# A change to a kernel

A Trainium2 kernel in raw Bass. Each change is traced through the code before it is run; then its result is given, and at the end why.

## The inputs

From the reference program:

~~~python
D_MODEL = 1024
BATCH = 1
SEQ = 256
DEPTH = 2
CHUNK = 64
N_META = 16
N_PAD = CHUNK - N_META
N_MIXERS = 2
RMS_EPS = 1e-6
L2_EPS = 1e-6
GDN_QK_HEADS = 8
GDN_V_HEADS = 16
GDN_HEAD_DIM = 128
GDN_CONV = 4
GDN_KEY_DIM = GDN_QK_HEADS * GDN_HEAD_DIM
GDN_VAL_DIM = GDN_V_HEADS * GDN_HEAD_DIM
GDN_QKV_DIM = 2 * GDN_KEY_DIM + GDN_VAL_DIM
GDN_IN = GDN_QKV_DIM + GDN_VAL_DIM + 2 * GDN_V_HEADS
ML_HEADS = 4
ML_QK_DIM = 128
ML_V_DIM = 256
ML_GATE_CAP = 15.0
ML_QK_TOT = ML_HEADS * ML_QK_DIM
ML_V_TOT = ML_HEADS * ML_V_DIM
ML_IN = 2 * ML_QK_TOT + 2 * ML_V_TOT + 2 * ML_HEADS
FFN_DIM = 2816
FFN_CONV = 3
N_GDN_LAYERS = (DEPTH + 1) // 2
N_ML_LAYERS = DEPTH // 2
DEPTH_2 = 1
MEM_LEN = 256
CHUNK_2 = 128
SG_GROUPS = 8
SG_GROUP_DIM = 64
SG_WIDTH = SG_GROUPS * SG_GROUP_DIM
MLA_HEADS = 8
MLA_NOPE = 64
MLA_ROPE = 32
MLA_V = 64
MLA_QK = MLA_NOPE + MLA_ROPE
MLA_Q_RANK = 384
MLA_KV_RANK = 256
MLA_WIDTH = MLA_HEADS * MLA_V
MEM_HEADS = 4
MEM_HEAD_DIM = 128
N_BRANCH = 3
def setup_inputs(seed=0):
    out = dict(first_inputs(seed))
    for name, value in second_inputs(seed + 1).items():
        if name != "x":
            out[name + "_2"] = value
    return out
def setup_inputs(seed=0):
    import zlib
    import numpy as np
    out = dict(_drawn_inputs(seed))
    spreads = {}
    factors = {'ffn_conv_b': 4.093,
     'ffn1_norm_2': 5.904,
     'mix_norm_2': 5.487,
     'b_gate_2': 8.0,
     'sg_ln_g_2': 22.352,
     'sg_ln_b_2': 47.763,
     'sg_b_2': 3.609,
     'mla_cq_norm_2': 8.0,
     'mla_ckv_norm_2': 8.0,
     'mla_q_norm_2': 8.0,
     'mla_k_norm_2': 8.0,
     'mem_norm_2': 8.0,
     'mem_q_norm_2': 8.0,
     'mem_k_norm_2': 8.0,
     'ffn2_norm_2': 6.057}
    for name, (base, spread) in spreads.items():
        noise = np.random.default_rng([zlib.crc32(name.encode()), seed]).standard_normal(out[name].shape)
        drawn = base * np.exp(spread * noise) if base else spread * noise
        out[name] = __import__('jax').numpy.asarray(drawn.astype(out[name].dtype))
    for name, factor in factors.items():
        out[name] = (out[name] * factor).astype(out[name].dtype)
    return out
~~~

## The kernel

This version passes the check below. Parts that the changes do not touch are left out, as marked.

~~~python
from contextlib import ExitStack
import numpy as np
import concourse.bass as bass
from concourse import mybir
F32 = mybir.dt.float32
F32R = mybir.dt.float32r
I32 = mybir.dt.int32
ALU = mybir.AluOpType
ACT = mybir.ActivationFunctionType
AX_X = mybir.AxisListType.X
P = 128
D = 1024
DB = D // P
SEQ = 256
META = 16
T = META + SEQ
TILES = [(0, META), (META, P), (META + P, P)]
HQ, HV = 8, 16
# ... lines 19 to 21 left out
MLA_H, NOPE, ROPE, QK = 8, 64, 32, 96
# ... lines 23 to 63 left out
        self.turn = SLOTS * per_product if parts < BANKS and per_product > 1 else SLOTS
def plan():
    out, slab, product, part = {}, 0, 0, 0
# ... lines 67 to 80 left out
PLAN, SLABS, STREAM_WORDS = plan()
# ... lines 82 to 89 left out
    at = 0
    for name, n in sizes:
        table[name] = (at, n)
# ... lines 93 to 114 left out
    def inc(self, ins, name, step=None):
        self.pos[name] = self.pos.get(name, 0) + 1
        if step is not None:
            key = (name, step)
            assert self.seen.get(key, self.pos[name]) == self.pos[name], key
            self.seen[key] = self.pos[name]
        self.seen[name] = max(self.seen.get(name, 0), self.pos[name])
        return ins.then_inc(self.sem(name), 1)
    def value(self, name, step, turn=0):
        per = self.counts.get(name, 1)
        at = per if step == "last" else self.counts.get((name, step), 1)
# ... lines 126 to 128 left out
    def at(self, name, step="last", turn=0):
        return self.sem(name), self.value(name, step, turn)
    def own(self, eng, name, turn=0):
# ... lines 132 to 134 left out
def program(nc, x_t, meta_t, mem_t, positions, stream, consts, params, sg_w_t, sg_bias, out_t, counts):
    with ExitStack() as ctx:
# ... lines 137 to 141 left out
        S = Steps(make_sem, counts)
# ... lines 143 to 159 left out
        ps = [ctx.enter_context(nc.psum_tensor(f"bank{i}", [P, 512], F32))[:, :] for i in range(8)]
        def cn(name, lo=0, n=None):
            at, size = CONST_COLS[name]
            return Cn[:, at + lo:at + lo + (size if n is None else n)]
# ... lines 164 to 166 left out
        def area(at, *shape, of=None):
            n = int(np.prod(shape))
            v = (work if of is None else of)[:, at:at + n]
            if len(shape) == 2:
                v = v.rearrange("p (a b) -> p a b", b=shape[1])
            if len(shape) == 3:
                v = v.rearrange("p (a b c) -> p a b c", b=shape[1], c=shape[2])
            return v
        ident, ones = cn("ident"), cn("ones")
# ... lines 176 to 180 left out
        class Unit:
            def __init__(self, ph, size, j, i, per_turn):
                self.j, self.ph = j, ph
                self.u = j if per_turn == 0 else i * per_turn + j
                self.at = j * size
                self.more = 0 if per_turn == 0 else i * (per_turn * size * ph.per_product)
                self.more4 = 0 if per_turn == 0 else i * (per_turn * size // BANKS)
            def ready(self, eng, m=0):
                later = 1 if self.ph.name in CROSSED and self.at + m == 0 else 0
                eng.wait_ge(product_done, self.more + (self.ph.part0 + (self.at + m + 1) * self.ph.per_product + later))
            def bank(self, m=0):
                return ps[(self.ph.product0 + self.at + m) % BANKS]
            def free(self, ins, m=0):
                return ins.then_inc(bank_free[(self.ph.product0 + self.at + m) % BANKS], 1)
            def was_read(self, eng, m=0, before=0):
                b = self.ph.product0 + self.at + m - before
                eng.wait_ge(bank_free[b % BANKS], self.more4 + (b // BANKS + 2))
# ... lines 198 to 217 left out
        def each_product(eng, name, size, body, table=None, turns=None, split=None, late=None, lag=0, between=None,
                         split_last=False, begin=None, end=None, tail=None):
# ... lines 220 to 282 left out
        def third_slab(eng, which, name):
            s = SPLIT_AT[PLAN[name].slab0] + SPLIT_SLOTS
            assert prepared[which] == s
            split_slab(eng, which, s)
# ... lines 287 to 293 stand in the diff
                nslab = ph.slab0 + j
                if ph.split:
                    done = SPLIT_AT[nslab] + 1
                    slot = (done - 1) % SPLIT_SLOTS
                    pe.wait_ge(lo_done, i * ph.turn + done if looped else done)
                else:
# ... lines 300 to 305 stand in the diff
                    begins, ends = part % ph.per_product == 0, part % ph.per_product == ph.per_product - 1
                    if begins:
# ... lines 308 to 351 left out
        A_HI, A_LO = (area(A_AT + i * DB * A_STEP, DB, A_STEP, of=work_r) for i in range(2))
        A2_HI, A2_LO = (area(A2_AT + i * DB * SEQ, DB, SEQ, of=work_r) for i in range(2))
        STEPS = 8
        def split_act(act, use, src, hi, blocks, n, ready=None):
# ... lines 356 to 377 left out
        def by_step(pe, use, per=1):
# ... lines 379 to 385 left out
        def square(act, k, src, n, kind="norm"):
# ... lines 387 to 389 left out
        def norm_act(act, use, src, blocks, n, width, ready=None, kind="norm", table=True):
# ... lines 391 to 426 left out
        def norm_pe(pe, use, blocks, n, kind="norm"):
# ... lines 428 to 432 left out
        def input_sum_pe(pe, use, k, n=SEQ):
# ... lines 434 to 438 left out
        def norm_dve(dve, use, n, src, gain, dst, blocks, add=None, kind="norm", after=None):
# ... lines 440 to 458 left out
        def rown_act(act, use, squares, n, rows, scale, eps, table=True):
            S.begin("rown_act")
            rown_squares(act, squares)
            if table:
                act.preload_act_table(ACT.Sqrt)
            act.wait_ge(*S.at("rown_pe", "sums", use))
            if use:
                act.wait_ge(*S.at("rown_dve", "rows", use - 1))
            S.inc(act.activation(rrow[0:rows, 1, 0:n], ps[5 if use == 3 else 4][0:rows, 0:n], ACT.Sqrt, bias=eps[0:rows, :], scale=scale), "rown_act", "root")
        def rown_dve(dve, use, n, rows):
            S.begin("rown_dve")
            dve.wait_ge(*S.at("rown_act", "root", use))
            S.inc(dve.reciprocal(rrow[0:rows, 0, 0:n], rrow[0:rows, 1, 0:n]), "rown_dve", "rows")
# ... lines 472 to 483 left out
        qkv = area(0, 32, T)
        raw_c = area(8704, 4, T + 3)
        conv_y = area(8704 + 4 * (T + 3), 4, T)
        rows_at = 8704 + 8 * T + 12
        R_BETA, R_G, R_EG, R_EGL, R_NBEG, R_X, R_Y, R_A, R_Z = range(9)
        row = [work[0:HV, rows_at + i * T:rows_at + (i + 1) * T] for i in range(8)] + [rrow[:, 1, :]]
# ... lines 490 to 500 stand in the diff
        names = ["vb", "free", "ktl", "A0T", "attn", "X", "XT", "vn"]
        def tile4(v):
            return v.rearrange("p (a b) -> p a b", b=P)
        buf = {2: {n: area(par0 + 512 * i, 4, P) for i, n in enumerate(names)},
# ... lines 505 to 508 left out
        below, level0, ident64 = in_half[:, 0:5, :], in_half[:, 5, :], in_half[:, 6, :]
        HALVES = (slice(0, 64), slice(64, P))
# ... lines 511 to 515 left out
        def halves_of(name):
            both = {c: buf[c][name].rearrange("p a b -> p (a b)").rearrange("p (i a b) -> p i a b", i=2, b=64) for c in (1, 2)}
            return [{c: both[c][:, i] for c in (1, 2)} for i in range(2)]
# ... lines 519 to 525 stand in the diff
        obc = area(8704, HV, T)
        osq = area(8704 + 16 * T, HV, T)
# ... lines 528 to 556 left out
        O_HI, O_LO = area(0, HV, T, of=work_r), area(8704 + 16 * T, HV, T, of=work_r)
# ... lines 558 to 609 left out
                    S.inc(dve.tensor_scalar(colv[0:n, c, q, :], src[:, q, :], sign, None, ALU.mult), "cols_dve")
                S.inc(dve.tensor_copy(colb[0:n, c, :], src[:, 3, :]), "cols_dve")
        CONV_AHEAD = 4
        at, n = PARAM_COLS["gdn_conv"]
        gdn_taps = Pm[:, at:at + n].rearrange("p (b t) -> p b t", t=4)
        def qkv_act(act):
            def project(un):
                act.wait_ge(*S.at("qkv_dve", turn=un.u))
                act.wait_ge(*S.at("qkv_act", turn=un.u))
# ... lines 619 to 624 stand in the diff
                S.inc(act.activation(qkv[:, un.u, :], conv_y[:, un.j % 4, :], ACT.Silu), "qkv_act", "silu")
                if 1 <= un.u <= 16:
                    act.wait_ge(*S.at("qkv_act", turn=un.u - 1 + CONV_AHEAD))
                    rown_squares(act, [(qkv[:, un.u - 1, :], sqh[:, un.u - 1, :])])
            def beside(slab):
                if slab == 1:
                    rows_beta_act(act)
                elif slab == 2:
                    rows_log_act(act)
# ... lines 634 to 642 stand in the diff
                S.begin("qkv_dve")
                un.was_read(dve)
                y, r = conv_y[:, un.j % 4, :], raw_c[:, un.j % 4, :]
                for t in (0, 1, 2):
# ... lines 647 to 652 stand in the diff
                elif slab == 6:
# ... lines 654 to 656 left out
                elif slab == 9:
                    S.own(dve, "cols_dve")
# ... lines 659 to 680 stand in the diff
        def bank(c, i):
            return ps[4 * (c % 2) + i]
        def two(v):
            return v.unsqueeze(2).broadcast_to([v.shape[0], v.shape[1], 2, v.shape[-1]])
        def by2(v):
            return v.rearrange("p (a b) n -> p a b n", b=2)
        def over(v, n):
            return v.unsqueeze(1).broadcast_to([v.shape[0], n, v.shape[-1]])
        def down(v, n):
            return v.unsqueeze(2).broadcast_to([v.shape[0], v.shape[1], n])
        def first_pool(pool):
            inc = lambda ins, step=None: S.inc(ins, "first_pool", step)
            pool.wait_ge(*S.at("rows_dve", "rows"))
            for q, src in ((1, row[R_BETA]), (2, row[R_G]), (3, row[R_EG])):
# ... lines 695 to 717 stand in the diff
            S.own(dve, "first_dve")
            S.inc(dve.tensor_tensor(c0["dec"], c0["dec"], down(colv[0:META, 0, 1, :], META), ALU.add), "first_dve", "diff")
        def first_decay_dve(dve):
            dve.wait_ge(*S.at("first_act", "dec"))
            S.inc(dve.tensor_tensor(c0["decb"], c0["dec"], bc0[0:META, 16:32, :], ALU.mult), "first_dve", "decb")
        def first_keys_dve(dve):
            dve.wait_ge(S.sem("first_rows_in"), 32)
            for u in (7, 15):
# ... lines 726 to 732 stand in the diff
            dve.wait_ge(*S.at("first_pe", "kq"))
            kk, kq = (ps[6][0:META, 128 * i:128 * (i + 1)].rearrange("p (a b) -> p a b", b=META) for i in range(2))
            inc(dve.tensor_tensor(by2(c0["A0T"]), two(kk), by2(c0["decb"]), ALU.mult))
            own()
            inc(dve.tensor_tensor(c0["Y"], c0["A0T"], over(lvl[0:META, 0, 0:META], HV), ALU.mult))
# ... lines 738 to 849 stand in the diff
        REST = slice(META, T)
# ... lines 851 to 858 stand in the diff
            return bank(1, 3) if c == 1 else bank(2, 1)
        def state(g, c):
            return St0[:, 4 * g:4 * g + 4, :] if c == 1 else St2
        def fetch_rows(pool, kind, g):
            lo, hi = ROWS[kind]
            if kind == "norm":
                dst = bc[:, lo:hi, :].rearrange("p (a b) t -> p a b t", b=2)
                src = on_all(scratch, g * (2 * T), (8 * T, 2), (T, 2), (1, T))
            else:
                dst, src = bc[:, lo:hi, REST], on_all(scratch, (4 * lo + 4 * g) * T + META, (T, 4), (1, SEQ))
            pool.dma_start(dst, src).then_inc(S.sem(f"{kind}_in"), 16)
        def ahead_pool(pool, g):
# ... lines 871 to 874 left out
            def next_rows(kind):
                if not last:
                    own()
# ... lines 878 to 883 stand in the diff
                t0, n = TILES[c]
# ... lines 885 to 890 stand in the diff
            for c in CHUNKS:
                t0, n = TILES[c]
                pool.wait_ge(*S.at("ahead_act", f"dec{c}", g))
                inc(pool.tensor_tensor(buf[c]["decb"], buf[c]["dec"], bc[:, 4:8, t0:t0 + n], ALU.mult), f"decb{c}")
                if c == 1:
                    inc(pool.tensor_tensor(qn[:, :, REST], qk[:, 0, g, :, REST], bc[:, 0:2, REST], ALU.mult), "qn")
            next_rows("norm")
# ... lines 898 to 903 stand in the diff
            arrived("eG")
            inc(pool.tensor_tensor(by2(qd[g % 2][:, :, REST]), two(qn[:, :, REST]), by2(bc[:, 12:16, REST]), ALU.mult), "qd")
# ... lines 906 to 908 left out
        def ahead_keys_dve(dve, g, c):
            if c == 1:
                S.begin("ahead_dve")
                dve.wait_ge(*S.at("ahead_pe", "kk", g))
# ... lines 913 to 919 stand in the diff
                S.begin("ahead_act")
            act.wait_ge(*S.at("ahead_pool", f"add{c}", g))
            for h in range(4):
                v = buf[c]["dec"][:, h, :]
                ins = act.activation(v, v, ACT.Exp, bias=colv[:, c, 1, 4 * g + h:4 * g + h + 1])
            S.inc(ins, "ahead_act", f"dec{c}")
        def ahead_x_act(act, g, c):
            act.wait_ge(*S.at("ahead_pe", f"X{c}", g))
            S.inc(act.activation(X64[c], packed(bank(c, 0)), ACT.Copy), "ahead_act", f"X{c}")
        def ahead_values_act(act, g, c):
            act.wait_ge(*S.at("ahead_pe", f"vtok{c}", g))
            for h in range(4):
                ins = act.activation(buf[c]["vb"][:, h, :], tile4(token_bank(c))[:, h, :], ACT.Copy, scale=colv[:, c, 0, 4 * g + h:4 * g + h + 1])
# ... lines 933 to 936 left out
        def by_halves(pe, out, left, right):
            for h in H4:
                for s in HALVES:
                    mm = pe.matmul(out[s, side(h)], left[s, h, :], right[s, h, :], start=True, stop=True)
            return mm
        id4 = ident64.unsqueeze(1).broadcast_to([P, 4, 64])
        def ahead_keys_pe(pe, g):
            S.begin("ahead_pe")
            pe.wait_ge(*S.at("ahead_pool", "kn", g))
            if g > 0:
                pe.wait_ge(*S.at("ahead_act", "vb2", g - 1))
            for c in CHUNKS:
# ... lines 949 to 955 stand in the diff
            if c == 2:
                pe.wait_ge(*S.at("ahead_dve", "A2", g))
            elif g > 0:
                pe.wait_ge(*S.at("scan_act", "vn1", g - 1))
            for h in H4:
                mm = pe.transpose(token_bank(c)[:, col(h)], qkv[:, 16 + 4 * g + h, t0:t0 + n], ident)
            S.inc(mm, "ahead_pe", f"vtok{c}")
        def ahead_scores_pe(pe, g, c):
            t0, n = TILES[c]
            pe.wait_ge(*S.at("ahead_pool", "qn", g))
            if g > 0:
                pe.wait_ge(*(S.at("scan_dve", "S", g - 1) if c == 1 else S.at("scan_act", "vn2", g - 1)))
            for h in range(2):
                k = kn[g % 2][:, h, t0:t0 + n]
                pe.matmul(score_bank(c)[:, col(h)], k, qn[:, h, t0:t0 + n], start=True, stop=True)
                mm = pe.transpose(score_bank(c)[:, col(2 + h)], k, ident)
            S.inc(mm, "ahead_pe", f"kq{c}")
        def ahead_x_pe(pe, g, c):
            pe.wait_ge(*S.at("ahead_pool", f"XT{c}", g))
            S.inc(by_halves(pe, bank(c, 0), XT64[c], id4), "ahead_pe", f"X{c}")
        def group_dve(dve, g, last):
            inc = lambda ins, step=None: S.inc(ins, "scan_dve", step)
            own = lambda: S.own(dve, "scan_dve", g)
            S.begin("scan_dve")
            cols = colv[:, :, :, :].rearrange("p c q (g h) -> p c q g h", h=4)
            def attn(c):
                dve.wait_ge(*S.at("ahead_pe", f"kq{c}", g))
                inc(dve.tensor_tensor(by2(buf[c]["attn"]), two(pair(score_bank(c), 0)), by2(buf[c]["dec"]), ALU.mult), f"attn{c}")
            def keys(c):
                inc(dve.tensor_tensor(by2(buf[c]["ktl"]), two(pair(score_bank(c), 1)), by2(down(cols[:, c, 2, g, :], P)), ALU.mult), f"ktl{c}")
# ... lines 986 to 990 left out
            def values(c, source):
                dve.wait_ge(*S.at("scan_pe", f"kS{c}", g))
                dve.wait_ge(*S.at("ahead_act", f"vb{c}", g))
                v = buf[c]["vb"]
                for h in H4:
                    inc(dve.scalar_tensor_tensor(out=v[:, h, :], in0=source[:, col(h)], scalar=colb[:, c, 4 * g + h:4 * g + h + 1], in1=v[:, h, :],
                                                 op0=ALU.mult, op1=ALU.add), f"R{c}.{h}")
# ... lines 998 to 1014 left out
                inc(dve.tensor_scalar(buf[c]["XT"][LOW, :, HIGH], packed(bank(c, 2))[LOW], -1.0, None, ALU.mult), f"XT{c}.{TOP}")
# ... lines 1016 to 1019 left out
            inc(dve.tensor_tensor(St2, St2, tile4(bank(1, 3)), ALU.add), "S")
# ... lines 1021 to 1025 left out
        def group_act(act, g, last):
# ... lines 1027 to 1030 left out
            for l in range(1, TOP):
                for c in CHUNKS:
                    act.wait_ge(*S.at("scan_pe", f"XT{c}.{l}", g))
                    if l < TOP - 1:
# ... lines 1035 to 1041 stand in the diff
                    ahead_exp(act, g + 1, l - 2)
            def new_values(c):
                act.wait_ge(*S.at("scan_pe", f"vn{c}", g))
                inc(act.activation(buf[c]["vn"], tile4(bank(c, 1)), ACT.Copy), f"vn{c}")
# ... lines 1046 to 1058 left out
        def group_pe(pe, g, last):
            inc = lambda ins, step=None: S.inc(ins, "scan_pe", step)
            S.begin("scan_pe")
            def by_x(c, l):
                if l == 1:
                    pe.wait_ge(*S.at("ahead_act", f"X{c}", g))
                inc(by_halves(pe, bank(c, 0), A64[c], X64[c]), f"Y{c}.{l}")
            def turned(c, l):
                if l == 1:
                    pe.wait_ge(*(S.at("ahead_act", "vb1", g) if c == 1 else S.at("scan_dve", "ktl2", g)))
                inc(by_halves(pe, bank(c, 1), X64[c], id4), f"XT{c}.{l}")
            def product(c, l):
                pe.wait_ge(*S.at("scan_dve", f"Y{c}.{l}", g))
                if l > 1:
# ... lines 1073 to 1078 stand in the diff
                pe.wait_ge(*(S.at("scan_dve", "ktl1", g) if c == 1 else S.at("scan_dve", "S", g)))
                for h in range(2):
# ... lines 1081 to 1083 left out
            def new_values(c):
                pe.wait_ge(*S.at("scan_dve", f"XT{c}.{TOP}", g))
# ... lines 1086 to 1089 left out
            def from_state(c):
                t0, n = TILES[c]
                pe.wait_ge(*S.at("ahead_pool", "qd", g))
                for h in H4:
                    pe.matmul(bank(c, 2)[:, col(h)], state(g, c)[:, h, :], qd[g % 2][:, h, t0:t0 + n], start=h == 0, stop=False)
            def from_chunk(c):
                pe.wait_ge(*S.at("scan_act", f"vn{c}", g))
# ... lines 1097 to 1144 left out
                ahead_scores_pe(pe, g + 1, 2)
        def scan_pool(pool):
# ... lines 1147 to 1178 stand in the diff
            eng.wait_ge(S.sem("group_out"), GROUPS + 1)
            eng.wait_ge(*S.at("scan_dve", turn=GROUPS - 1))
            eng.wait_ge(*S.at("ahead_pool", turn=GROUPS - 1))
        def gate_pool(pool):
            pool.wait_ge(*S.at("rown_dve", "rows", 1))
            pool.dma_start(scr_o, rrow[:, 0, :]).then_inc(S.sem("o_rows_out"), 16)
            pool.wait_ge(S.sem("o_rows_out"), 16)
            pool.dma_start(obc, on_all(scr_o, 0, (T, HV), (1, T))).then_inc(S.sem("o_rows_in"), 16)
# ... lines 1187 to 1617 left out
        def input_dve(dve, k, use, gain_of, n=SEQ):
# ... lines 1619 to 1624 left out
        def input_scale_dve(dve, use, n=SEQ):
# ... lines 1626 to 2057 left out
        A2 = lambda k: a[:, k, 0:SEQ]
# ... lines 2059 to 2212 left out
            dve.memset(rs[:, 0, 16:20], 0.0).then_inc(S.sem("qkv_act"), CONV_AHEAD)
# ... lines 2214 to 2222 left out
            dve.wait_ge(S.sem("qkv_act"), CONV_AHEAD)
# ... lines 2224 to 2321 left out
        def _(pe):
# ... lines 2323 to 2338 left out
            def idle_products(pe):
                for i in range(8):
# ... lines 2341 to 2347 stand in the diff
            stream_pe(pe, "gdn_z", a_parts(1, T), T)
            stream_pe(pe, "gdn_out", split_input(pe, O_HI, O_LO, T, by_step(pe, 2, per=2)), T)
            for layer in range(2):
                if layer:
                    stream_pe(pe, "ml_in", split_input(pe, A_HI, A_LO, T, gates_block), T, lead=1, after_block=lambda k: input_sum_pe(pe, 1, k, T),
                              between=lambda slab: ml_in_pe(pe, slab))
# ... lines 2354 to 2422 left out
        for at, src in places:
# ... lines 2424 to 2430 left out
    qkv = 2 * HQ * P + HV * P
# ... lines 2432 to 2469 left out
        at, n = CONST_COLS[name]
# ... lines 2471 to 2484 left out
    half = ROPE // 2
# ... lines 2486 to 2505 left out
        at, n = PARAM_COLS[name]
# ... lines 2507 to 2552 left out
~~~

## The check

Each version is built for the chip and then run in the instruction-level simulator with its race detector on. The run must end, and the outputs must be finite and agree with the reference within bounds. A version can fail by a data race, a semaphore race, a deadlock, NaN or inf, wrong values, a read of memory that it has not written, or a refusal by the build. The simulator fills memory that was never written with NaN and refuses most reads of bytes that still belong to an earlier tile.

## Change 1, to the kernel above

~~~diff
--- before.py
+++ after.py
@@ -287,7 +287,7 @@
             prepared[which] += 1
         def nothing(unit):
             pass
-        def stream_pe(pe, name, x, n, between=None, lead=0, after_block=None, after_lead=None):
+        def stream_pe(pe, name, x, n, between=None, lead=0, after_block=None, after_lead=None, inside=None):
             ph = PLAN[name]
             kb = ph.blocks // ph.parts
             def slab(j, i, looped):
@@ -300,6 +300,8 @@
                     arrived = 16 * (nslab // SLOTS + 1)
                     pe.wait_ge(weights_in[nslab % SLOTS], i * (4 * ph.turn) + arrived if looped else arrived)
                 for m in range(ph.parts):
+                    if inside is not None and m > 0:
+                        inside(j, m)
                     part = part_of(ph, j) if ph.parts == 1 else j * ph.parts + m
                     b = ph.product0 + part // ph.per_product
                     free = b // BANKS + 1
@@ -490,11 +492,11 @@
         sqh = area(8704 + 16 * T, 16, T)
         colv = sb("colv", [P, 3, 3, HV])
         colb = sb("colb", [P, 3, HV])
-        bc = area(8704, 16, T)
-        qn = area(8704 + 4352, 2, T)
-        kn = [area(8704 + 4896, 2, T), area(6144, 2, T, of=spare)]
-        qd = [area(8704 + 5440, 4, T), area(8704 + 6528, 4, T)]
-        St2 = area(8704 + 8128, 4, P)
+        bc = area(8704 + 16 * T, 16, T)
+        qn = area(8704, 2, T)
+        kn = [area(8704 + 544, 2, T), area(6144, 2, T, of=spare)]
+        qd = [area(8704 + 1088, 4, T), area(8704 + 2176, 4, T)]
+        St2 = area(8704 + 3264, 4, P)
         par0 = 8704 + 8704
         mixw = mix[:, :, :].rearrange("p a b -> p (a b)")
         sqw = sq[:, :, :].rearrange("p a b -> p (a b)")
@@ -519,7 +521,7 @@
         A64, Aoff = halves_of("A0T")
         Yc, XT64 = halves_of("Y")
         X64, _ = halves_of("X")
-        vb0, ktl0 = (area(par0 + 2048 * i, HV, P) for i in range(2))
+        vb0, ktl0 = area(rows_at + 4, HV, P), area(6144, HV, P, of=spare)
         c0 = {n: mixw[0:META, 256 * i:256 * (i + 1)].rearrange("p (a b) -> p a b", b=META)
               for i, n in enumerate(("dec", "decb", "A0T", "attn", "X", "XT", "Am", "Y"))}
         kn0, qn0 = (sqw[:, 1024 + 128 * i:1024 + 128 * (i + 1)].rearrange("p (a b) -> p a b", b=META) for i in range(2))
@@ -619,6 +621,10 @@
                 un.ready(act)
                 act.activation(raw_c[:, un.j % 4, 3:T + 3], un.bank()[:, 0:T], ACT.Copy)
                 un.free(act.activation(conv_y[:, un.j % 4, :], un.bank()[:, 0:T], ACT.Copy, scale=gdn_taps[:, un.u, 3:4]))
+                if un.u == 26:
+                    first_x_act(act)
+                if un.u in (27, 29, 31):
+                    first_y_act(act, (un.u - 25) // 2)
             def silu(un):
                 S.begin("qkv_act")
                 act.wait_ge(*S.at("qkv_dve", turn=un.u + CONV_AHEAD))
@@ -634,9 +640,8 @@
                 elif slab == 5:
                     rows_exp_act(act)
                 elif slab == 10:
+                    rown_act(act, 0, [], T, 16, cn("l2_scale")[0:16, :], cn("l2_eps"), table=False)
                     first_decay_act(act)
-                elif slab == 12:
-                    rown_act(act, 0, [], T, 16, cn("l2_scale")[0:16, :], cn("l2_eps"), table=False)
             each_product(act, "gdn_qkv", 1, project, split="hi", late=silu, lag=2, between=beside)
         def qkv_dve(dve):
             def body(un):
@@ -647,6 +652,16 @@
                     S.own(dve, "qkv_dve", un.u + CONV_AHEAD)
                     S.inc(dve.scalar_tensor_tensor(out=y, in0=r[:, t:t + T], scalar=gdn_taps[:, un.u, t:t + 1], in1=y,
                                                    op0=ALU.mult, op1=ALU.add), "qkv_dve")
+                if un.u == 20:
+                    rown_dve(dve, 0, T, 16)
+                elif un.u == 23:
+                    first_keys_dve(dve)
+                elif un.u == 24:
+                    first_inverse_dve(dve)
+                elif un.u in (28, 30):
+                    first_level_dve(dve, (un.u - 26) // 2)
+                elif un.u == 29:
+                    first_values_dve(dve, (0, 1))
             def beside(slab):
                 if slab == 3:
                     rows_sum_dve(dve)
@@ -659,22 +674,29 @@
                     first_diff_dve(dve)
                 elif slab == 11:
                     first_decay_dve(dve)
-                elif slab == 13:
-                    rown_dve(dve, 0, T, 16)
-                elif slab == 15:
-                    first_keys_dve(dve)
             each_product(dve, "gdn_qkv", 1, body, split="lo", between=beside)
-        def qkv_pe(pe, slab):
-            if slab == 7:
+        def qkv_pe(pe, u):
+            if u == 14:
                 rows_pe(pe)
-            if slab == 4:
+            if u == 6:
                 pe.wait_ge(consts_in, 16)
-            for k in (2 * slab - 8, 2 * slab - 7) if 4 <= slab < 12 else ():
+            for k in (u - 6, u - 5) if u % 2 == 0 and 6 <= u <= 20 else ():
                 pe.wait_ge(S.sem("rown_squares"), k + 1)
                 mm = pe.matmul(ps[4][0:16, 0:T], cn("row_of", 15 - k, 16), sqh[:, k, :], start=(k == 0), stop=(k == 15))
                 if k == 15:
                     S.begin("rown_pe")
                     S.inc(mm, "rown_pe", "sums")
+            if u == 25:
+                first_products_pe(pe)
+            elif u == 27:
+                first_x_pe(pe)
+            elif u in (28, 30):
+                first_y_pe(pe, (u - 26) // 2)
+            elif u in (29, 31):
+                first_xx_pe(pe, (u - 27) // 2)
+                if u == 29:
+                    first_tokens_pe(pe, 0, 4)
+                    first_tokens_pe(pe, 1, 5)
         L0, L1 = 4, 7
         TOP = L1 - 1
         lvl = cn("level").rearrange("p (l b) -> p l b", b=P)
@@ -695,23 +717,24 @@
                 pool.dma_start(scratch[16 * q:16 * q + 16, :], src).then_inc(S.sem("scan_rows_out"), 16)
             pool.wait_ge(S.sem("scan_rows_out"), 48)
             pool.dma_start(bc0[:, 16:64, :], on_all(scratch, 16 * T, (T, 48), (1, META))).then_inc(S.sem("first_rows_in"), 16)
+            pool.wait_ge(*S.at("rown_pe", "sums", 0))
+            for kind in ("G", "beta", "eG"):
+                fetch_rows(pool, kind, 0)
             pool.wait_ge(*S.at("rown_dve", "rows", 0))
             pool.dma_start(scratch[0:16, :], rrow[:, 0, :]).then_inc(S.sem("scan_rows_out"), 16)
             pool.wait_ge(S.sem("scan_rows_out"), 64)
             pool.dma_start(bc0[:, 0:16, :], on_all(scratch, 0, (T, 16), (1, META))).then_inc(S.sem("first_rows_in"), 16)
-            pool.wait_ge(*S.at("cols_dve"))
-            pool.wait_ge(*S.at("qkv_act", turn=31 + CONV_AHEAD))
-            for kind in ("G", "norm", "beta", "eG"):
-                fetch_rows(pool, kind, 0)
+            fetch_rows(pool, "norm", 0)
             for l in range(1, L0):
                 if l == 1:
                     pool.wait_ge(*S.at("first_dve", "XT0"))
                 else:
                     pool.wait_ge(*S.at("first_pe", f"Y{l - 1}"))
                 inc(pool.tensor_tensor(c0["Am"], c0["A0T"], over(lvl[0:META, l, 0:META], HV), ALU.mult), f"Am{l}")
+        def first_zeros_pool(pool):
             pool.wait_ge(*S.at("first_pe", "o"))
             for c in CHUNKS:
-                inc(pool.memset(buf[c]["XT"][:, :, LOW], 0.0))
+                S.inc(pool.memset(buf[c]["XT"][:, :, LOW], 0.0), "first_zeros")
         def first_diff_dve(dve):
             dve.wait_ge(S.sem("first_rows_in"), 16)
             S.inc(dve.tensor_tensor(c0["dec"], bc0[0:META, 32:48, :], over(cn("causal")[0:META, 0:META], HV), ALU.add), "first_dve")
@@ -726,7 +749,7 @@
                 dve.wait_ge(*S.at("qkv_act", turn=u + CONV_AHEAD))
             S.inc(dve.tensor_tensor(kn0, qkv[:, 8:16, 0:META], bc0[:, 8:16, :], ALU.mult), "first_dve")
             S.inc(dve.tensor_tensor(qn0, qkv[:, 0:8, 0:META], bc0[:, 0:8, :], ALU.mult), "first_dve", "kn")
-        def first_dve(dve):
+        def first_inverse_dve(dve):
             inc = lambda ins, step=None: S.inc(ins, "first_dve", step)
             own = lambda: S.own(dve, "first_dve")
             own()
@@ -738,112 +761,141 @@
             own()
             inc(dve.tensor_tensor(c0["XT"], over(ident[0:META, 0:META], HV), c0["Y"], ALU.subtract), "XT0")
             inc(dve.tensor_tensor(by2(c0["attn"]), two(kq), by2(c0["dec"]), ALU.mult), "attn")
-            def values(half):
-                dve.wait_ge(*S.at("first_pe", f"vtok{half}"))
-                for b in (2 * half, 2 * half + 1):
-                    inc(dve.tensor_tensor(vb0[0:META, 4 * b:4 * b + 4, :], tile4(ps[2 + b][0:META, :]),
-                                          down(colv[0:META, 0, 0, 4 * b:4 * b + 4], P), ALU.mult), "vb" if b == 3 else None)
-            for l in range(1, L0):
-                if l < L0 - 1:
-                    dve.wait_ge(*S.at("first_pe", f"XX{l}"))
-                    inc(dve.tensor_tensor(c0["X"], c0["X"], ps[7][0:META, 256:512].rearrange("p (a b) -> p a b", b=META), ALU.subtract))
-                dve.wait_ge(*S.at("first_pe", f"XXT{l}"))
-                inc(dve.tensor_tensor(c0["XT"], c0["XT"], ps[6][0:META, 256:512].rearrange("p (a b) -> p a b", b=META), ALU.subtract), f"XT{l}")
-                if l == 1:
-                    for b in range(2):
-                        kt = two(tile4(ps[b][0:META, :]))
-                        inc(dve.tensor_tensor(by2(ktl0[0:META, 8 * b:8 * b + 8, :]), kt, by2(down(colv[0:META, 0, 2, 8 * b:8 * b + 8], P)), ALU.mult),
-                            "ktl" if b else None)
-                    values(0)
-                elif l == 2:
-                    values(1)
+        def first_level_dve(dve, l):
+            inc = lambda ins, step=None: S.inc(ins, "first_dve", step)
+            if l < L0 - 1:
+                dve.wait_ge(*S.at("first_pe", f"XX{l}"))
+                inc(dve.tensor_tensor(c0["X"], c0["X"], ps[7][0:META, 256:512].rearrange("p (a b) -> p a b", b=META), ALU.subtract))
+            dve.wait_ge(*S.at("first_pe", f"XXT{l}"))
+            inc(dve.tensor_tensor(c0["XT"], c0["XT"], ps[6][0:META, 256:512].rearrange("p (a b) -> p a b", b=META), ALU.subtract), f"XT{l}")
+        FIRST_TOKENS = (4, 5, 2, 3)
+        def first_values_dve(dve, quarters):
+            for b in quarters:
+                dve.wait_ge(*S.at("first_pe", f"vtok{b}"))
+                S.inc(dve.tensor_tensor(vb0[0:META, 4 * b:4 * b + 4, :], tile4(ps[FIRST_TOKENS[b]][0:META, :]),
+                                        down(colv[0:META, 0, 0, 4 * b:4 * b + 4], P), ALU.mult), "first_dve", f"vb{b}")
+        def first_dve(dve):
+            inc = lambda ins, step=None: S.inc(ins, "first_dve", step)
+            first_level_dve(dve, L0 - 1)
+            first_values_dve(dve, (2, 3))
+            dve.wait_ge(*S.at("first_pe", "ktok"))
+            for b in range(2):
+                kt = two(tile4(ps[4 + b][0:META, :]))
+                inc(dve.tensor_tensor(by2(ktl0[0:META, 8 * b:8 * b + 8, :]), kt, by2(down(colv[0:META, 0, 2, 8 * b:8 * b + 8], P)), ALU.mult),
+                    f"ktl{b}")
+            for c in CHUNKS:
+                ahead_keys_dve(dve, 0, c)
             dve.wait_ge(*S.at("first_pe", "S"))
             for b in range(2):
                 inc(dve.tensor_copy(St0[:, 4 * b:4 * b + 4, :], tile4(ps[b])), "S" if b else None)
         def first_decay_act(act):
             act.wait_ge(*S.at("first_dve", "diff"))
             S.inc(act.activation(c0["dec"], c0["dec"], ACT.Exp), "first_act", "dec")
+        def first_x_act(act):
+            act.wait_ge(*S.at("first_pe", "X"))
+            S.inc(act.activation(c0["X"], ps[7][0:META, 256:512].rearrange("p (a b) -> p a b", b=META), ACT.Copy), "first_act", "X")
+        def first_y_act(act, l):
+            act.wait_ge(*S.at("first_pe", f"Y{l}"))
+            S.inc(act.activation(c0["Y"], ps[7][0:META, 0:256].rearrange("p (a b) -> p a b", b=META), ACT.Copy), "first_act", f"Y{l}")
         def first_act(act):
             inc = lambda ins, step=None: S.inc(ins, "first_act", step)
             act.wait_ge(*S.at("first_pe", "masks"))
-            inc(act.activation(below, ps[5][:, 0:320].rearrange("p (a b) -> p a b", b=64), ACT.Copy))
             for s in HALVES:
                 inc(act.activation(level0[s, :], lvl[s, 0, s], ACT.Copy))
-                inc(act.activation(ident64[s, :], ident[s, s], ACT.Copy), "masks" if s.start else None)
-            act.wait_ge(*S.at("first_pe", "X"))
-            inc(act.activation(c0["X"], ps[7][0:META, 256:512].rearrange("p (a b) -> p a b", b=META), ACT.Copy), "X")
-            for l in range(1, L0):
-                act.wait_ge(*S.at("first_pe", f"Y{l}"))
-                inc(act.activation(c0["Y"], ps[7][0:META, 0:256].rearrange("p (a b) -> p a b", b=META), ACT.Copy), f"Y{l}")
-            act.wait_ge(*S.at("first_pe", "vn"))
+                inc(act.activation(ident64[s, :], ident[s, s], ACT.Copy), "squares" if s.start else None)
+            for c in CHUNKS:
+                ahead_exp(act, 0, c)
             for b in range(4):
+                act.wait_ge(*S.at("first_pe", f"vn{b}"))
                 inc(act.activation(vb0[0:META, 4 * b:4 * b + 4, :], tile4(ps[2 + b][0:META, :]), ACT.Copy), "vn" if b == 3 else None)
+            inc(act.activation(below, ps[7][:, 0:320].rearrange("p (a b) -> p a b", b=64), ACT.Copy), "masks")
             act.wait_ge(*S.at("first_pe", "S"))
             for b in (2, 3):
                 inc(act.activation(St0[:, 4 * b:4 * b + 4, :], tile4(ps[b]), ACT.Copy), "S" if b == 3 else None)
+            for c in CHUNKS:
+                ahead_x_act(act, 0, c)
             act.wait_ge(*S.at("first_pe", "o"))
-            inc(act.activation(qkv[:, 16:32, 0:META], ps[6][:, 0:256].rearrange("p (a b) -> p a b", b=META), ACT.Copy), "o")
-        def first_pe(pe):
-            inc = lambda ins, step=None: S.inc(ins, "first_pe", step)
-            small = lambda b, half, h: ps[b][0:META, 256 * half + h * META:256 * half + (h + 1) * META]
-            for l in range(1, TOP):
-                for s in HALVES:
-                    mm = pe.matmul(ps[5][s, (l - 1) * 64:l * 64], lvl[s, l, s], ident[s, s], start=True, stop=True)
-            inc(mm, "masks")
+            inc(act.activation(qkv[:, 16:32, 0:META], ps[2][:, 0:256].rearrange("p (a b) -> p a b", b=META), ACT.Copy), "o")
+        def small(b, half, h):
+            return ps[b][0:META, 256 * half + h * META:256 * half + (h + 1) * META]
+        def first_products_pe(pe):
             pe.wait_ge(*S.at("first_dve", "kn"))
             for h in range(HQ):
                 pe.matmul(small(6, 0, h), kn0[:, h, :], kn0[:, h, :], start=True, stop=True)
                 mm = pe.matmul(small(6, 0, 8 + h), kn0[:, h, :], qn0[:, h, :], start=True, stop=True)
-            inc(mm, "kq")
-            def keys():
-                pe.wait_ge(*S.at("qkv_act", turn=31 + CONV_AHEAD))
-                for h in range(HQ):
-                    mm = pe.transpose(ps[h // 4][0:META, h % 4 * P:(h % 4 + 1) * P], kn0[:, h, :], ident)
-                inc(mm, "ktok")
-            def values(half):
-                for h in range(8 * half, 8 * half + 8):
-                    mm = pe.transpose(ps[2 + h // 4][0:META, h % 4 * P:(h % 4 + 1) * P], qkv[:, 16 + h, 0:META], ident)
-                inc(mm, f"vtok{half}")
+            S.inc(mm, "first_pe", "kq")
+        def first_x_pe(pe):
             pe.wait_ge(*S.at("first_dve", "XT0"))
             for h in range(HV):
                 mm = pe.transpose(small(7, 1, h), c0["XT"][:, h, :], ident[0:META, 0:META])
-            inc(mm, "X")
-            for l in range(1, L0):
-                pe.wait_ge(*S.at("first_pool", f"Am{l}"))
-                if l == 1:
-                    pe.wait_ge(*S.at("first_act", "X"))
-                pe.wait_ge(*S.at("first_dve", f"XT{l - 1}"))
+            S.inc(mm, "first_pe", "X")
+        def first_y_pe(pe, l):
+            pe.wait_ge(*S.at("first_pool", f"Am{l}"))
+            if l == 1:
+                pe.wait_ge(*S.at("first_act", "X"))
+            pe.wait_ge(*S.at("first_dve", f"XT{l - 1}"))
+            for h in range(HV):
+                mm = pe.matmul(small(7, 0, h), c0["Am"][:, h, :], c0["X"][:, h, :], start=True, stop=True)
+            S.inc(mm, "first_pe", f"Y{l}")
+        def first_xx_pe(pe, l):
+            pe.wait_ge(*S.at("first_act", f"Y{l}"))
+            if l < L0 - 1:
                 for h in range(HV):
-                    mm = pe.matmul(small(7, 0, h), c0["Am"][:, h, :], c0["X"][:, h, :], start=True, stop=True)
-                inc(mm, f"Y{l}")
-                if l == 1:
-                    keys()
-                elif l == 2:
-                    pe.wait_ge(*S.at("first_act", "masks"))
-                    values(1)
-                pe.wait_ge(*S.at("first_act", f"Y{l}"))
-                if l < L0 - 1:
-                    for h in range(HV):
-                        mm = pe.matmul(small(7, 1, h), c0["XT"][:, h, :], c0["Y"][:, h, :], start=True, stop=True)
-                    inc(mm, f"XX{l}")
-                if l == 1:
-                    pe.wait_ge(*S.at("first_dve", "attn"))
-                for h in range(HV):
-                    mm = pe.matmul(small(6, 1, h), c0["Y"][:, h, :], c0["XT"][:, h, :], start=True, stop=True)
-                inc(mm, f"XXT{l}")
-                if l == 1:
-                    values(0)
+                    mm = pe.matmul(small(7, 1, h), c0["XT"][:, h, :], c0["Y"][:, h, :], start=True, stop=True)
+                S.inc(mm, "first_pe", f"XX{l}")
+            if l == 1:
+                pe.wait_ge(*S.at("first_dve", "attn"))
+            for h in range(HV):
+                mm = pe.matmul(small(6, 1, h), c0["Y"][:, h, :], c0["XT"][:, h, :], start=True, stop=True)
+            S.inc(mm, "first_pe", f"XXT{l}")
+        def first_tokens_pe(pe, quarter, b):
+            pe.wait_ge(*S.at("qkv_act", turn=19 + 4 * quarter + CONV_AHEAD))
+            for h in range(4):
+                mm = pe.transpose(ps[b][0:META, h * P:(h + 1) * P], qkv[:, 16 + 4 * quarter + h, 0:META], ident)
+            S.inc(mm, "first_pe", f"vtok{quarter}")
+        def first_pe(pe):
+            inc = lambda ins, step=None: S.inc(ins, "first_pe", step)
+            of_qkv = lambda u: Unit(PLAN["gdn_qkv"], 1, u, 0, 0)
+            first_y_pe(pe, L0 - 1)
+            pe.wait_ge(*S.at("first_dve", "vb1"))
+            for h in range(HQ):
+                mm = pe.transpose(ps[4 + h // 4][0:META, h % 4 * P:(h % 4 + 1) * P], kn0[:, h, :], ident)
+            inc(mm, "ktok")
+            of_qkv(29).was_read(pe)
+            first_tokens_pe(pe, 2, 2)
+            first_xx_pe(pe, L0 - 1)
+            for l in range(1, TOP):
+                for s in HALVES:
+                    mm = pe.matmul(ps[7][s, (l - 1) * 64:l * 64], lvl[s, l, s], ident[s, s], start=True, stop=True)
+            inc(mm, "masks")
+            of_qkv(30).was_read(pe)
+            first_tokens_pe(pe, 3, 3)
+            of_qkv(31).was_read(pe)
+            ahead_keys_pe(pe, 0)
             pe.wait_ge(*S.at("first_dve", f"XT{L0 - 1}"))
             for h in range(HV):
+                if h % 4 == 0:
+                    pe.wait_ge(*S.at("first_dve", ("vb2", "vb3", "ktl0", "ktl1")[h // 4]))
                 mm = pe.matmul(ps[2 + h // 4][0:META, h % 4 * P:(h % 4 + 1) * P], c0["XT"][:, h, :], vb0[0:META, h, :], start=True, stop=True)
-            inc(mm, "vn")
+                if h % 4 == 3:
+                    inc(mm, f"vn{h // 4}")
+            pe.wait_ge(*S.at("ahead_dve", "A2", 0))
             pe.wait_ge(*S.at("first_act", "vn"))
             for h in range(HV):
                 mm = pe.matmul(ps[h // 4][:, h % 4 * P:(h % 4 + 1) * P], ktl0[0:META, h, :], vb0[0:META, h, :], start=True, stop=True)
             inc(mm, "S")
+            ahead_values_pe(pe, 0, 1)
+            pe.wait_ge(*S.at("first_act", "masks"))
+            ahead_scores_pe(pe, 0, 1)
+            ahead_x_pe(pe, 0, 1)
+            pe.wait_ge(*S.at("first_act", "S"))
+            ahead_values_pe(pe, 0, 2)
+            pe.wait_ge(*S.at("first_dve", "S"))
+            ahead_x_pe(pe, 0, 2)
             for h in range(HV):
-                mm = pe.matmul(ps[6][:, h * META:(h + 1) * META], vb0[0:META, h, :], c0["attn"][:, h, :], start=True, stop=True)
+                mm = pe.matmul(ps[2][:, h * META:(h + 1) * META], vb0[0:META, h, :], c0["attn"][:, h, :], start=True, stop=True)
             inc(mm, "o")
+            ahead_scores_pe(pe, 0, 2)
         CHUNKS = (1, 2)
         LOW, HIGH = HALVES
         GROUPS = 4
@@ -851,8 +903,8 @@
         ROWS = {"norm": (0, 4), "beta": (4, 8), "G": (8, 12), "eG": (12, 16)}
         pair = lambda v, i: tile4(v)[:, 2 * i:2 * i + 2, :]
         packed = lambda v: v[:, 0:4 * 64].rearrange("p (h n) -> p h n", n=64)
-        def kk_bank(c):
-            return bank(2, 3)[:, 256 * (c - 1):256 * c].rearrange("p (h n) -> p h n", n=P)
+        def kk_bank(c, g):
+            return (bank(2, 3) if g else ps[0])[:, 256 * (c - 1):256 * c].rearrange("p (h n) -> p h n", n=P)
         def token_bank(c):
             return bank(1, 1) if c == 1 else bank(2, 3)
         def score_bank(c):
@@ -878,6 +930,8 @@
                     fetch_rows(pool, kind, g + 1)
             S.begin("ahead_pool")
             arrived("G")
+            if g == 0:
+                Unit(PLAN["gdn_qkv"], 1, 31, 0, 0).ready(pool)
             if g > 0:
                 pool.wait_ge(*S.at("scan_dve", "attn1", g - 1))
             for c in CHUNKS:
@@ -885,6 +939,8 @@
                 inc(pool.tensor_tensor(buf[c]["dec"], bc[:, 8:12, t0:t0 + n], over(cn("causal")[:, 0:P], 4), ALU.add), f"add{c}")
             next_rows("G")
             arrived("norm")
+            if g == 0:
+                pool.wait_ge(*S.at("qkv_act", turn=31 + CONV_AHEAD))
             qk = work[:, 0:16 * T].rearrange("p (s g h t) -> p s g h t", s=2, h=2, t=T)
             inc(pool.tensor_tensor(kn[g % 2][:, :, REST], qk[:, 1, g, :, REST], bc[:, 2:4, REST], ALU.mult), "kn")
             arrived("beta")
@@ -898,6 +954,8 @@
             next_rows("beta")
             for c in CHUNKS:
                 pool.wait_ge(*S.at("ahead_dve", f"A{c}", g))
+                if g == 0 and c == 1:
+                    pool.wait_ge(*S.at("first_act", "squares"))
                 inc(pool.tensor_tensor(XT64[c], A64[c], over(level0, 4), ALU.mult))
                 own()
                 inc(pool.tensor_tensor(XT64[c], over(ident64, 4), XT64[c], ALU.subtract), f"XT{c}")
@@ -913,7 +971,7 @@
             inc = lambda ins, step=None: S.inc(ins, "ahead_dve", step)
             dve.wait_ge(*S.at("ahead_pool", f"decb{c}", g))
             for out, rows, cols in ((A64[c][LOW], LOW, LOW), (A64[c][HIGH], HIGH, HIGH), (Aoff[c][LOW], LOW, HIGH)):
-                ins = inc(dve.tensor_tensor(by2(out), two(kk_bank(c)[rows, :, cols]), by2(buf[c]["decb"][rows, :, cols]), ALU.mult),
+                ins = inc(dve.tensor_tensor(by2(out), two(kk_bank(c, g)[rows, :, cols]), by2(buf[c]["decb"][rows, :, cols]), ALU.mult),
                           f"A{c}" if cols != rows else None)
         def ahead_exp(act, g, c):
             if c == 1:
@@ -949,7 +1007,7 @@
                 t0, n = TILES[c]
                 for h in range(2):
                     k = kn[g % 2][:, h, t0:t0 + n]
-                    mm = pe.matmul(kk_bank(c)[:, h, :], k, k, start=True, stop=True)
+                    mm = pe.matmul(kk_bank(c, g)[:, h, :], k, k, start=True, stop=True)
             S.inc(mm, "ahead_pe", "kk")
         def ahead_values_pe(pe, g, c):
             t0, n = TILES[c]
@@ -1035,7 +1093,7 @@
                         inc(act.activation(XT64[c], packed(bank(c, 1)), ACT.Copy), f"XT{c}.{l}")
                     else:
                         if g == 0 and c == 1:
-                            act.wait_ge(*S.at("first_pool"))
+                            act.wait_ge(*S.at("first_zeros"))
                         for s in HALVES:
                             inc(act.activation(buf[c]["XT"][s, :, s], packed(bank(c, 1))[s], ACT.Copy), f"XT{c}.{l}" if s.start else None)
                 if l in (3, 4) and not last:
@@ -1073,6 +1131,8 @@
                     pe.wait_ge(*S.at("scan_act", f"XT{c}.{l - 1}", g))
                 elif g > 0:
                     pe.wait_ge(*(S.at("scan_act", "o1", g - 1) if c == 1 else (S.sem("group_out"), g + 1)))
+                elif c == 2:
+                    pe.wait_ge(*S.at("first_act", "o"))
                 inc(by_halves(pe, bank(c, 2), XT64[c], Yc[c]), f"XX{c}.{l}")
             def keys_on_state(c, out):
                 t0, n = TILES[c]
@@ -1147,32 +1207,19 @@
             first_pool(pool)
             for g in range(GROUPS):
                 ahead_pool(pool, g)
+                if g == 0:
+                    first_zeros_pool(pool)
         def scan_dve(dve):
             first_dve(dve)
-            for c in CHUNKS:
-                ahead_keys_dve(dve, 0, c)
             for g in range(GROUPS):
                 group_dve(dve, g, g == GROUPS - 1)
         def scan_act(act):
             act.preload_act_table(ACT.Exp)
             first_act(act)
-            for c in CHUNKS:
-                ahead_exp(act, 0, c)
-            for c in CHUNKS:
-                ahead_x_act(act, 0, c)
             for g in range(GROUPS):
                 group_act(act, g, g == GROUPS - 1)
         def scan_pe(pe):
             first_pe(pe)
-            pe.wait_ge(*S.at("first_dve", "S"))
-            pe.wait_ge(*S.at("first_act", "o"))
-            ahead_keys_pe(pe, 0)
-            ahead_values_pe(pe, 0, 1)
-            ahead_scores_pe(pe, 0, 1)
-            ahead_x_pe(pe, 0, 1)
-            ahead_values_pe(pe, 0, 2)
-            ahead_x_pe(pe, 0, 2)
-            ahead_scores_pe(pe, 0, 2)
             for g in range(GROUPS):
                 group_pe(pe, g, g == GROUPS - 1)
         def scan_done(eng):
@@ -2341,7 +2388,8 @@
                     pe.matmul(ps[6][:, 0:T], ones, cn("causal"), start=True, stop=True)
             first_norm_pe(pe)
             stream_pe(pe, "gdn_ba", ba_input, T)
-            stream_pe(pe, "gdn_qkv", a_parts(0, T), T, lead=1, between=lambda slab: qkv_pe(pe, slab))
+            stream_pe(pe, "gdn_qkv", a_parts(0, T), T, lead=1, between=lambda slab: qkv_pe(pe, 2 * slab),
+                      inside=lambda slab, part: qkv_pe(pe, 2 * slab + part))
             scan_pe(pe)
             pe.wait_ge(S.sem("group_out"), GROUPS + 1)
             rown_pe(pe, 1, lambda k: osq[:, k, :], 16, 1, T, 16)
~~~

### Trace

1. Hunks in order.
- `stream_pe` gains `inside`, called for parts m > 0.
- `bc` moves to 8704+16T; `qn`, `kn[0]`, `qd`, `St2` move down to 8704 onward.
- `vb0` moves to `rows_at + 4`; `ktl0` moves to `spare` at 6144.
- `project` calls `first_x_act` (u=26) and `first_y_act` (27, 29, 31).
- `rown_act` moves to slab 10; `rown_dve` to u=20; first-chunk DVE pieces to u=23 to 30.
- `qkv_pe` is indexed by unit; row sums into ps[4] at u=6 to 20; first-chunk PE pieces at u=25 to 31 (banks 4 to 7).
- `first_pool`: G, beta, eG fetched after `rown_pe` sums; two waits removed; memsets move to `first_zeros_pool`.
- `first_dve`, `first_act`, `first_pe` are reordered and absorb group 0 of the ahead functions; "o" goes to ps[2], masks to ps[7].
- `kk_bank` uses ps[0] for g=0.
- New waits in `ahead_pool` (three), `group_act`, `product`.
- `scan_pe` loses two waits; the `gdn_qkv` call passes `inside`.

2. Addresses, in words of `work`, T=272.
- `raw_c` 8704 to 9804, `conv_y` 9804 to 10892, `rows_at` 10892, rows to 13068.
- `sqh` and the new `bc`: 13056 to 17408. `par0` = 17408.
- `qn` 8704 to 9248, `kn[0]` to 9792, `qd[0]` 9792 to 10880, `qd[1]` to 11968, `St2` 11968 to 12480.
- `vb0` 10896 to 12944, over rows 0 to 7 on 16 partitions.
- `ktl0` is `spare` 6144 to 8192; `kn[1]` is `spare` 6144 to 6688. They overlap.

3. `bc` over `sqh`. Readers of `sqh` are the 16 row matmuls, the last at u=20 (k=14, 15), incrementing "sums". The pool waits `S.at("rown_pe", "sums", 0)` before the fetches. Matmuls complete in order (the Trainium skill, "TensorE: Matmul & The Clock Gate"), so all reads are done. Each matmul waited `rown_squares`, which orders the writes too. The `scratch` source is covered by `scan_rows_out` 48. `row[7]` (R_A) reaches 13068, but the norm fetch that covers it follows `rown_dve`, long after the rows phase.

4. Row sums earlier: any cycle? PE at u=20 needs square 15, made in `silu(16)`, which with lag 2 follows `project(18)`; product 18 is already issued. `rown_act` at slab 10 waits for sums, which need nothing later from ACT. `rown_dve` at DVE u=20 waits for the root. `first_decay_act` waits on "diff", issued by DVE at slab 9 or thereabouts. No cycle. The loops of `each_product` and the slab timing are left out.

5. Chain through u=23 to 31.
- DVE u=23 "kn" → PE u=25 "kq" → DVE u=24 "XT0". PE needs banks freed only up to unit 20 to get there.
- PE u=27 "X" → ACT u=26 "X". ACT has freed unit 26 first; PE before product 27 needs unit 23 freed.
- PE u=28 Y1 waits pool "Am1", which needs only "XT0". ACT u=27 copies Y1.
- PE u=29 XX1, XXT1, then tokens waiting `silu(19)` and `silu(23)`, both behind ACT.
- DVE u=28 level 1, u=29 values. PE u=30 Y2 waits "XT1"; DVE u=28 needs `was_read` of unit 28, given by ACT after Y1.
- ACT u=29 Y2, PE u=31 XX2, product 31, DVE u=30 "XT2", `first_y_pe(3)`, ACT u=31 Y3.
The waits form a chain without a loop.

6. Semaphore counts inside `each_product`. The new calls increment `first_*` names with absolute positions. If `gdn_qkv` ran as a hardware loop, tests such as `un.u == 26` would fail; the printed `1 <= un.u <= 16` shows `un.u` is a plain number. `ahead_*` functions call `S.begin` once per group, at its start, and keep their order: kk, vtok1, kq1, X1, vtok2, X2, kq2, the same as `group_pe` is expected to use; those lines are left out.

7. Which banks do products use? `ps[(product0 + at + m) % BANKS]`; the value of BANKS is left out, and `more4` together with ps[4] held through the stream indicates 4. `of_qkv(29).was_read` precedes the write to ps[2], 30 precedes ps[3], 31 precedes ps[0]. That fits product0 % 4 = 1, one product for `gdn_ba`; `plan` is left out. ps[1] then held unit 28, freed by ACT before unit 29 on the same engine, and ACT's later increments are waited on.

8. ps[4], ps[5]. Tokens at u=29 overwrite ps[4], read by `rown_act`; PE has since waited on `first_act` "Y1", later on ACT. ps[5] was read by the rows code, before increments PE has waited on. "ktok" waits "vb1". The vn matmuls write banks 2, 3, 4, 5 after "vb2", "vb3", "ktl0", "ktl1", the last DVE readers of exactly those banks. Closed by that tuple.

9. ps[6], ps[7] collisions, by bank.
- XX1 writes ps[7] after "Y1"; DVE reads ps[7] after XX1; Y2 writes after "XT1", later on DVE than the X read.
- ACT reads Y2 after "Y2", which follows DVE's read. XXT2 writes ps[6] after "XT1".
- Masks write ps[7][:, 0:320] after `first_xx_pe(3)` waited for "Y3", and Y3 waited "XT2".
- `below` is copied after vn; `ahead_scores_pe(0,1)` overwrites bank(1,3)=ps[7] after "masks".
All are ordered.

10. Late banks. "S" writes ps[0] to ps[3] after "A2" (last read of kk in ps[0]) and "vn". `ahead_values_pe(0,1)` writes ps[5] and X1 ps[4], both after "vn". vtok2 writes ps[3] after `first_act` "S"; X2 writes ps[0], kq2 ps[1], after `first_dve` "S"; "o" writes ps[2] after `first_act` "S". `product` c=2 reuses ps[2] after "o". The waits dropped from `scan_pe` are each replaced.

11. Cycle among ACT, pool, DVE? ACT: masks wait, "squares", `ahead_exp` waiting "add1". Pool reaches "add" after Am3 (needs Y2) and product 31. "kn" needs `silu(31)`, issued before `first_act`. "decb" needs "dec"; A needs kk and decb. PE waits "kn", then "XT3", vn, "A2". DVE does ktl before `ahead_keys_dve`. No loop appears.

12. `qn`, `kn[0]`, `qd[0]` over `raw_c`/`conv_y`: pool waits `qkv_act` turn 35 first; `silu(31)` waited on DVE unit 31. `qd[0]` ends at 10880, below `vb0`.

13. `vb0` over the rows. Written at DVE u=29. The last row readers are the scratch DMAs (done, since `first_rows_in` 32 follows `scan_rows_out` 64) and the PE transposes of `rows_pe`, which DVE waited for before slab 9.

14. `kn[1]`, `qd[1]`, `St2` over `ktl0`/`vb0`. `ahead_pool(1)` writes `kn[1]` after `first_zeros_pool` waited for "o", later than "S" on PE, so both overlays are free. `St2` is written in the scan; its first write is in left-out lines, behind PE steps after "o".

15. `buf[c]["dec"]` is written after product 31 only, and `XT64`, `A64` now before "o". If `buf[1]` lies in `mix`/`sq` with `c0`, `kn0` or `bc0`, overlap is possible; the definitions of `buf[1]` and `bc0` are left out. `level0`/`ident64` are read after "squares". "o" overwrites `qkv[:, 16:32, 0:META]`, read by earlier PE transposes; ahead values read other columns.

16. Weighing. No printed line shows a certain fault. The riskiest printed access is the early fetch into `bc` over `sqh`, closed by `pool.wait_ge(*S.at("rown_pe", "sums", 0))`. The remaining risk is a race in the unseen layout of step 15. The forecast is a pass.

Verdict before the run: it passes the check (chance of passing: 62 in 100).

### Result

The version passed the check. It also gave the right result on a Trainium2 chip.

## Why change 1 passed

A near version failed with a data race:

~~~text
PsumBankConflict: PSUM bank conflict (core 0): Activation READ(bank6) and the earlier PE WRITE(bank6) both use PSUM bank 6, partitions 0-31, and nothing orders them: the earlier instruction is PE instruction #1063 and engine Activation is only synchronized with PE instructions through #1052.
Prior Instruction I-8203 :  PE Matmult out=[dt.float32@bank6_set+448:[[512, 64], [1, 64]]] in=[dt.float32@w_spare_set+2432:[[8192, 64], [1, 64]], dt.float32@w_spare_set+4032:[[8192, 64], [1, 64]]] start_tensor_calc=True stop_tensor_calc=True tile_size=(64, 64) tile_position=(0, 0) 
[cut]
~~~

From that version to this one:

~~~diff
--- before.py
+++ after.py
@@ -891,9 +891,9 @@
             pe.wait_ge(*S.at("first_act", "S"))
             ahead_values_pe(pe, 0, 2)
+            pe.wait_ge(*S.at("first_dve", "S"))
             ahead_x_pe(pe, 0, 2)
             for h in range(HV):
                 mm = pe.matmul(ps[2][:, h * META:(h + 1) * META], vb0[0:META, h, :], c0["attn"][:, h, :], start=True, stop=True)
             inc(mm, "o")
-            pe.wait_ge(*S.at("first_dve", "S"))
             ahead_scores_pe(pe, 0, 2)
         CHUNKS = (1, 2)
@@ -906,6 +906,4 @@
         def kk_bank(c, g):
             return (bank(2, 3) if g else ps[0])[:, 256 * (c - 1):256 * c].rearrange("p (h n) -> p h n", n=P)
-        def x_bank(c, g):
-            return bank(c, 0) if g else ps[6][:, 256 * (c - 1):256 * c]
         def token_bank(c):
             return bank(1, 1) if c == 1 else bank(2, 3)
@@ -986,5 +984,5 @@
         def ahead_x_act(act, g, c):
             act.wait_ge(*S.at("ahead_pe", f"X{c}", g))
-            S.inc(act.activation(X64[c], packed(x_bank(c, g)), ACT.Copy), "ahead_act", f"X{c}")
+            S.inc(act.activation(X64[c], packed(bank(c, 0)), ACT.Copy), "ahead_act", f"X{c}")
         def ahead_values_act(act, g, c):
             act.wait_ge(*S.at("ahead_pe", f"vtok{c}", g))
@@ -1033,5 +1031,5 @@
         def ahead_x_pe(pe, g, c):
             pe.wait_ge(*S.at("ahead_pool", f"XT{c}", g))
-            S.inc(by_halves(pe, x_bank(c, g), XT64[c], id4), "ahead_pe", f"X{c}")
+            S.inc(by_halves(pe, bank(c, 0), XT64[c], id4), "ahead_pe", f"X{c}")
         def group_dve(dve, g, last):
             inc = lambda ins, step=None: S.inc(ins, "scan_dve", step)
~~~

The change moves group 0 of the ahead work into `first_pe`, where PSUM banks are still being emptied. The tightest place is chunk 2's X. `ahead_x_pe(pe, 0, 2)` writes `bank(2, 0)`, which is `ps[0]`, and DVE is copying `St0` out of `ps[0]` and `ps[1]`. The line `pe.wait_ge(*S.at("first_dve", "S"))` placed before it orders the two, and it also covers the later write to `ps[1]`.

The near version put that wait off until `ahead_scores_pe(pe, 0, 2)` by sending both X results to one bank: `ps[6][:, 256 * (c - 1):256 * c]`. Its message names an ACT read of bank6 and an unordered earlier PE write at `+448`, which is 256 + 3·64, the last head of chunk 2's half. The reader is `ahead_x_act` for c=1, which waits only on "X1" while PE goes on to write X2. The count fits: from #1052 to #1063 are 11 PE instructions, the four transposes of `ahead_values_pe(pe, 0, 2)` and seven matmuls of X2, the seventh being head 3 on partitions 0 to 63.

The rule comes from the Trainium skill, "PSUM — Partial Sum Buffer": two engines collide on the same bank and quadrant even at different columns, and the chip then raises an error. The near version on a chip: not run.

Here X1 goes to `ps[4]` and X2 to `ps[0]`, so ACT's read of X1 meets no PE write. Both versions have the wait; only its earlier place, before X2, comes with that move. Removing it alone was not run.

The trace in hindsight. Step 10 decided it: X1 in `ps[4]` after "vn", X2 in `ps[0]` after `first_dve` "S".

Step 1 is wrong to list the wait in `group_act` as new: it is the old wait, renamed from "first_pool" to "first_zeros". Step 11 is true, though its list leaves out `arrived("G")`, which also precedes "add". Step 14 is true as well: `qd[1]` (10880 to 11968) is written later on the pool than `kn[1]`, after the same "o" wait.

Steps 4, 6, 7, 13 and 14 rested on left-out lines; BANKS = 4 and product0 % 4 = 1 were inferred. The result settles step 15: the detector found no race in the unseen layout.

To carry over. When PE work is pulled earlier and given a PSUM place, list its writes by bank, not by column range. Two results in column halves of one bank collide if ACT or DVE reads the first while PE writes the second in the same quadrant, and a write into a bank and quadrant still being copied out needs a wait that covers that copy.
